# A change to a kernel

A Trainium2 kernel in Tile. Each change is traced through the code before it is run; then its result is given, and at the end why.

## The inputs

From the reference program:

~~~python
D_MODEL = 2048
BATCH = 1
SEQ = 256
DEPTH = 2
N_A_LAYERS = DEPTH // 2
N_B_LAYERS = DEPTH - N_A_LAYERS
CONV_WIDTH = 31
HEAD_DIM = 128
N_HEADS = D_MODEL // HEAD_DIM
N_KV_HEADS = 4
GROUP = N_HEADS // N_KV_HEADS
WINDOWS = (128, 512, 2048)
DILATIONS = (1, 4, 16)
BLOCK = 128
PAD_UNIT = math.lcm(*DILATIONS) * BLOCK
ROPE_THETA = 500000.0
ROT_DIM = HEAD_DIM // 4
D_FF = 4 * D_MODEL
NORM_EPS = 1e-6
LN_EPS = 1e-5
kernel_name = "yoco_conformer_dilated_hybrid"
_drawn_inputs = setup_inputs
def setup_inputs(seed: int = 0) -> dict:
    key = jax.random.key(seed)
    ks = jax.random.split(key, 20)
    D = D_MODEL
    f32 = jnp.float32
    def nrm(k, shape, scale):
        return jax.random.normal(k, shape, f32) * scale
    return {
        "x": nrm(ks[0], (BATCH, SEQ, D), 1.0),
        "norm_mix": 1.0 + nrm(ks[1], (DEPTH, D), 0.01),
        "norm_mlp": 1.0 + nrm(ks[2], (DEPTH, D), 0.01),
        "conv_w_in": nrm(ks[3], (N_A_LAYERS, D, 2 * D), D ** -0.5),
        "conv_b_in": nrm(ks[4], (N_A_LAYERS, 2 * D), 0.02),
        "conv_w_dw": nrm(ks[5], (N_A_LAYERS, CONV_WIDTH, D), CONV_WIDTH ** -0.5),
        "conv_b_dw": nrm(ks[6], (N_A_LAYERS, D), 0.02),
        "conv_ln_g": 1.0 + nrm(ks[7], (N_A_LAYERS, D), 0.01),
        "conv_ln_b": nrm(ks[8], (N_A_LAYERS, D), 0.02),
        "conv_w_out": nrm(ks[9], (N_A_LAYERS, D, D), D ** -0.5),
        "conv_b_out": nrm(ks[10], (N_A_LAYERS, D), 0.02),
        "kv_norm": 1.0 + nrm(ks[11], (D,), 0.01),
        "w_kv": nrm(ks[12], (D, 2 * N_KV_HEADS * HEAD_DIM), D ** -0.5),
        "attn_w_q": nrm(ks[13], (N_B_LAYERS, D, N_HEADS * HEAD_DIM), D ** -0.5),
        "attn_w_o": nrm(ks[14], (N_B_LAYERS, N_HEADS * HEAD_DIM, D), (N_HEADS * HEAD_DIM) ** -0.5),
        "mlp_w_in": nrm(ks[15], (DEPTH, D, D_FF), D ** -0.5),
        "mlp_w_out": nrm(ks[16], (DEPTH, D_FF, D), D_FF ** -0.5),
        "final_norm": 1.0 + nrm(ks[17], (D,), 0.01),
    }
def setup_inputs(seed=0):
    import zlib
    import numpy as np
    out = dict(_drawn_inputs(seed))
    spreads = {}
    factors = {'norm_mix': 8.0,
     'norm_mlp': 5.094,
     'conv_b_in': 4.06,
     'conv_ln_g': 7.894,
     'conv_ln_b': 4.591,
     'conv_b_out': 2.69,
     'kv_norm': 34.566,
     'final_norm': 32.13,
     'conv_b_dw': 4.216}
    for name, (base, spread) in spreads.items():
        noise = np.random.default_rng([zlib.crc32(name.encode()), seed]).standard_normal(out[name].shape)
        drawn = base * np.exp(spread * noise) if base else spread * noise
        out[name] = __import__('jax').numpy.asarray(drawn.astype(out[name].dtype))
    for name, factor in factors.items():
        out[name] = (out[name] * factor).astype(out[name].dtype)
    return out
~~~

## The kernel

This version passes the check below.

~~~python
import math
from contextlib import ExitStack
import numpy as np
import concourse.bass as bass
import concourse.tile as tile
from concourse import mybir
from concourse.masks import make_identity
from concourse._compat import with_exitstack
F32 = mybir.dt.float32
F32R = mybir.dt.float32r
AF = mybir.ActivationFunctionType
ALU = mybir.AluOpType
AX = mybir.AxisListType
PSUM = bass.MemoryType.PSUM
P = 128
D = 2048
T = 256
KT = D // P
TAPS = 31
HALO = TAPS - 1
HD = 128
NH = 16
NKV = 4
GRP = NH // NKV
ROT = 32
FQ = 4
NORM_EPS = 1e-6
LN_EPS = 1e-5
MASKED = -1.0e30
VEC = ["gm0", "gm1", "gl0", "gl1", "gkv", "gf", "ba", "bg", "bdw", "lng", "lnb", "bout"]
VCOL = {n: i * KT for i, n in enumerate(VEC)}
WDW = len(VEC) * KT
NVEC = WDW + KT * TAPS
LOOK = 4
RAWS = 3
N0 = 4
LAST = 13
S1_PLAIN = {0, 1, 2, 3, 4, 5, 11, 28}
POOL_LO = (set(range(39)) - {28}) | set(range(183, 202, 2))
SLOTS = 8
PIECES = [(6, 1), (5, 2)]
PE_TAPS = {15: (18, [(6, 1)])}
DIAGS = {11: [15]}
Y_SPLIT = {0: 2, 1: 9, 2: 16}
SHIFT = 10
CENTER = {12: [0, 3, 7], 13: [1, 2, 5, 6], 14: [4, 12, 13], 15: [8, 9, 10, 11, 14, 15]}
AHEAD = {13: 31, 14: 34, 15: 34}
@with_exitstack
def decoder_kernel(ctx, tc, xT, vec, rope, mask, w_in, w_out, w_k, w_v, w_q, w_o, m_in, m_out, out):
    nc = tc.nc
    pool = lambda name, bufs, **kw: ctx.enter_context(tc.tile_pool(name=name, bufs=bufs, **kw))
    const = pool("const", 1)
    wp = pool("wp", RAWS + 2 * LOOK)
    actp = pool("actp", 32)
    tp = pool("tp", 7)
    sp = pool("sp", 4)
    psp = pool("psp", 8, space=PSUM)
    order = []
    for c in range(KT):
        order += [(w_in[c], 2 * c not in S1_PLAIN), (w_in[KT + c], 2 * c + 1 not in S1_PLAIN)]
    order += [(w_out[f], True) for f in range(KT)]
    def mlp_order(layer):
        o = []
        for q in range(FQ):
            o += [(m_in[layer, q * KT + f], True) for f in range(KT)]
            o += [(m_out[layer, q, f], True) for f in range(KT)]
        return o
    order += mlp_order(0)
    order += [(w_k[i], True) for i in range(NKV)] + [(w_v[i], True) for i in range(4)]
    order += [(w_q[i], True) for i in range(NH)] + [(w_o[i], True) for i in range(KT)]
    order += mlp_order(1)
    raws, ready = [], []
    n_used = [0]
    live, ROOM = {True: 0, False: 0}, {True: RAWS, False: 4}
    def load():
        while len(raws) < min(len(order), n_used[0] + LOOK + RAWS):
            i = len(raws)
            src, split = order[i]
            if live[split] == ROOM[split]:
                break
            live[split] += 1
            raw = wp.tile([P, D], F32, name="raw", tag="w")
            if i == 0:
                for j in range(2):
                    nc.sync.dma_start(out=raw[:, j * D // 2:(j + 1) * D // 2], in_=src[:, j * D // 2:(j + 1) * D // 2])
                    nc.sync.dma_start(out=h[:, 4 * j + 4:4 * j + 8, :], in_=xT[:, 4 * j + 4:4 * j + 8, :])
            else:
                nc.sync.dma_start(out=raw, in_=src)
            raws.append(raw)
    def free(split):
        live[split] -= 1
        load()
    def split_upto(n):
        while len(ready) < min(len(order), n):
            load()
            i = len(ready)
            if i == len(raws):
                break
            raw = raws[i]
            if not order[i][1]:
                ready.append((raw, None))
                continue
            hi = wp.tile([P, D], F32R, name="hi", tag="w")
            lo = wp.tile([P, D], F32R, name="lo", tag="w")
            nc.scalar.copy(out=hi, in_=raw)
            eng = nc.gpsimd if i in POOL_LO else nc.vector
            eng.tensor_tensor(out=lo, in0=raw, in1=hi.bitcast(F32), op=ALU.subtract)
            ready.append((hi, lo))
            free(True)
    def take():
        split_upto(n_used[0] + 1)
        w = ready[n_used[0]]
        n_used[0] += 1
        return w
    def refill():
        split_upto(n_used[0] + LOOK)
    vecs = const.tile([P, NVEC], F32, name="vecs")
    nc.scalar.dma_start(out=vecs[:, :KT], in_=vec[:, :KT])
    h = const.tile([P, KT, T], F32, name="h")
    nc.sync.dma_start(out=h[:, 0:4, :], in_=xT[:, 0:4, :])
    ROOM[False] = 1
    load()
    nc.sync.dma_start(out=h[:, 12:16, :], in_=xT[:, 12:16, :])
    ROOM[False] = 4
    load()
    nc.sync.dma_start(out=vecs[:, KT:], in_=vec[:, KT:])
    nc.scalar.preload_act_table(AF.Sigmoid)
    ones_d = const.tile([P, P], F32, name="ones_d")
    nc.gpsimd.memset(ones_d, 1.0 / D)
    ident = const.tile([P, P], F32, name="ident")
    make_identity(nc, ident)
    neg_half = const.tile([P, 2], F32, name="neg_half")
    nc.gpsimd.memset(neg_half, -0.5)
    def col(name, f):
        c = VCOL[name] + f
        return vecs[:, c:c + 1]
    def tap(c, j):
        i = WDW + c * TAPS + j
        return vecs[:, i:i + 1]
    def ps_tile():
        return psp.tile([P, 512], F32, name="ps")
    def tmp():
        return tp.tile([P, T], F32, name="t")
    def product(ps, w, acts, ks):
        hi, lo = w
        for k in ks:
            wh, wl = hi[:, k * P:(k + 1) * P], lo[:, k * P:(k + 1) * P]
            a = acts[k]
            nc.tensor.matmul(ps, lhsT=wh, rhs=a.rearrange("p i t -> p (i t)"), start=k == 0, stop=False)
            nc.tensor.matmul(ps[:, :T], lhsT=wl, rhs=a[:, 0, :], start=False, stop=k == KT - 1)
    def joined(dst, ps):
        nc.scalar.copy(out=dst, in_=ps[:, T:])
        nc.vector.tensor_tensor(out=dst, in0=ps[:, :T], in1=dst, op=ALU.add)
    def product3(ps, w, acts, ks):
        hi, lo = w
        for k in ks:
            wh, wl = hi[:, k * P:(k + 1) * P], lo[:, k * P:(k + 1) * P]
            a = acts[k]
            nc.tensor.matmul(ps, lhsT=wh, rhs=a[:, 0, :], start=k == 0, stop=False)
            nc.tensor.matmul(ps, lhsT=wh, rhs=a[:, 1, :], start=False, stop=False)
            nc.tensor.matmul(ps, lhsT=wl, rhs=a[:, 0, :], start=False, stop=k == KT - 1)
    def plain_product(ps, w, act_of, ks):
        for k in ks:
            nc.tensor.matmul(ps, lhsT=w[:, k * P:(k + 1) * P], rhs=act_of(k), start=k == 0, stop=k == KT - 1)
    def act_tile(dtype=F32R):
        return actp.tile([P, 2, T], dtype, name="act")
    def split_into(a, src):
        nc.scalar.copy(out=a[:, 0, :], in_=src)
        nc.vector.tensor_tensor(out=a[:, 1, :], in0=src, in1=a[:, 0, :].bitcast(F32), op=ALU.subtract)
    def scaled_split(f, gain):
        a = act_tile()
        nc.scalar.activation(out=a[:, 0, :], in_=h[:, f, :], func=AF.Copy, scale=col(gain, f))
        nc.vector.scalar_tensor_tensor(
            out=a[:, 1, :], in0=h[:, f, :], scalar=col(gain, f), in1=a[:, 0, :].bitcast(F32),
            op0=ALU.mult, op1=ALU.subtract)
        return a
    def col_sums(st, s, first, last):
        for b in range(2):
            nc.tensor.matmul(st[:, b:b + 1], lhsT=s[:, b * P:(b + 1) * P], rhs=ones_d[:, 0:1],
                             start=first and b == 0, stop=last and b == 1, skip_group_check=True)
    def inv_root(ms):
        rc = sp.tile([P, 2], F32, name="rc")
        nc.gpsimd.tensor_tensor(out=rc, in0=ms, in1=neg_half, op=ALU.pow)
        return rc
    def spread(pb, rc):
        for b in range(2):
            nc.tensor.transpose(out=pb[:, b * P:(b + 1) * P], in_=rc[:, b:b + 1].broadcast_to([P, P]), identity=ident)
    class Rms:
        def __init__(self, by_pool=0):
            self.sums = []
            self.n = 0
            self.by_pool = by_pool
        def add(self, f):
            s = tmp()
            nc.scalar.activation(out=s, in_=h[:, f, :], func=AF.Square)
            if self.n in (0, self.by_pool, KT - 1):
                self.sums.append(s)
            else:
                eng = nc.gpsimd if self.n < self.by_pool else nc.vector
                eng.tensor_tensor(out=self.sums[-1], in0=self.sums[-1], in1=s, op=ALU.add)
            self.n += 1
        def columns(self):
            st = ps_tile()
            for i, s in enumerate(self.sums):
                col_sums(st, s, i == 0, i == len(self.sums) - 1)
            ms = sp.tile([P, 2], F32, name="ms")
            nc.vector.tensor_scalar(out=ms, in0=st[:, 0:2], scalar1=NORM_EPS, scalar2=None, op0=ALU.add)
            self.rc = inv_root(ms)
            return self.rc
        def rows(self):
            pb = ps_tile()
            spread(pb, self.rc)
            rb = tmp()
            nc.scalar.copy(out=rb, in_=pb[:, :T])
            return rb
    with ExitStack() as s1:
        prodp = s1.enter_context(tc.tile_pool(name="prodp", bufs=3))
        up = s1.enter_context(tc.tile_pool(name="up", bufs=1))
        ys = [act_tile(F32) for _ in range(KT // 2)]
        y_of = lambda k: ys[k // 2][:, k % 2, :]
        y_hl = []
        us = [up.tile([P, HALO + T], F32, name=f"u{i}") for i in range(2)]
        for u in us:
            nc.vector.memset(u[:, :HALO], 0.0)
        ones_s = up.tile([P, P], F32, name="ones_s")
        nc.gpsimd.memset(ones_s, 1.0 / (SHIFT * P))
        accs = [ps_tile() for _ in range(2)]
        rms = Rms(by_pool=9)
        for k in range(KT):
            with tc.high_priority(40):
                nc.vector.tensor_scalar(out=y_of(k), in0=h[:, k, :], scalar1=col("gm0", k), scalar2=None, op0=ALU.mult)
            rms.add(k)
        vs = []
        v_of = lambda c: vs[c // 2][:, c % 2, :]
        def conv(c, u):
            n_pe, pieces = PE_TAPS.get(c, (0, PIECES))
            j = 0
            pd = None
            if n_pe:
                pd = ps_tile()
                for i in range(n_pe):
                    nc.tensor.matmul(pd[:, :T], lhsT=diags[c][i], rhs=u[:, i:i + T],
                                     start=i == 0, stop=i == n_pe - 1)
                j = n_pe
            bufs, refills = [], []
            carry = 2
            def slot(buf, i):
                return buf[:, i // 2, :, i % 2]
            def scaled(buf, slots):
                nonlocal j
                for i in slots:
                    nc.scalar.activation(out=slot(buf, i), in_=u[:, j:j + T], func=AF.Copy, scale=tap(c, j))
                    j += 1
            for n, m in pieces:
                buf = prodp.tile([P, SLOTS // 2, T, 2], F32, name="prod")
                scaled(buf, range(carry, carry + n))
                if m:
                    room = slice(carry + m, carry + 2 * m)
                    for i in range(carry, carry + m):
                        nc.gpsimd.tensor_tensor(out=slot(buf, i), in0=slot(buf, i), in1=slot(buf, i + m), op=ALU.add)
                    refills.append((buf, range(SLOTS)[room]))
                bufs.append((buf, carry + n))
                carry = 1
            for buf, slots in refills:
                scaled(buf, slots)
            last = bufs[0][0]
            for i, j in enumerate(range(j, TAPS)):
                a = accs[i % 2][:, :T]
                x = u[:, j:j + T]
                if i == 0:
                    nc.vector.tensor_scalar(out=a, in0=x, scalar1=tap(c, j), scalar2=col("bdw", c),
                                            op0=ALU.mult, op1=ALU.add)
                elif i == 1:
                    nc.vector.tensor_scalar(out=a, in0=x, scalar1=tap(c, j), scalar2=None, op0=ALU.mult)
                else:
                    nc.vector.scalar_tensor_tensor(out=a if j < TAPS - 2 else slot(last, i % 2), in0=x,
                                                   scalar=tap(c, j), in1=a, op0=ALU.mult, op1=ALU.add)
            if c % 2 == 0:
                vs.append(act_tile(F32))
            for i, (buf, n) in enumerate(bufs):
                dst = slot(bufs[i + 1][0], 0) if i + 1 < len(bufs) else v_of(c)
                nc.vector.tensor_reduce(out=dst, in_=buf[:, :n // 2].rearrange("p j t i -> p t j i"), axis=AX.XY,
                                        op=ALU.add)
            if n_pe:
                nc.vector.tensor_tensor(out=v_of(c), in0=pd[:, :T], in1=v_of(c), op=ALU.add)
        rb, diags = None, {}
        def s1_product(c, mid=None):
            ps = ps_tile()
            hi, lo = take()
            if lo is None:
                for k in range(KT):
                    if mid is not None and k in mid:
                        mid[k]()
                    plain_product(ps[:, :T], hi, y_of, [k])
                free(False)
            else:
                product3(ps[:, :T], (hi, lo), y_hl, range(KT))
            return ps[:, :T]
        pmean = None
        shift = None
        centered = []
        def center(c):
            nc.vector.tensor_tensor(out=v_of(c), in0=v_of(c), in1=shift, op=ALU.subtract)
            s = tmp()
            nc.scalar.activation(out=s, in_=v_of(c), func=AF.Square)
            centered.append((c, s))
        def statistics():
            while centered:
                c, s = centered.pop(0)
                if c >= SHIFT:
                    col_sums(st[:, 2:4], v_of(c), False, c == KT - 1)
                col_sums(st, s, c == 0, c == KT - 1)
        split_upto(2)
        for c in range(KT):
            if c == 0:
                pa = s1_product(0)
                rbs = []
                pg = s1_product(0, {2: rms.columns, 6: lambda: rbs.append(rms.rows())})
                rb = rbs[0]
                for k in range(KT):
                    nc.vector.tensor_tensor(out=y_of(k), in0=y_of(k), in1=rb, op=ALU.mult)
                ta, tg = tmp(), tmp()
                nc.vector.tensor_tensor(out=tg, in0=pg, in1=rb, op=ALU.mult)
                nc.vector.tensor_tensor(out=ta, in0=pa, in1=rb, op=ALU.mult)
                pa, pg = ta, tg
            else:
                pa = s1_product(c)
                statistics()
                pg = s1_product(c)
            sig = tmp()
            u = us[c % 2]
            with tc.high_priority(300):
                nc.scalar.activation(out=sig, in_=pg, func=AF.Sigmoid, bias=col("bg", c))
                nc.vector.scalar_tensor_tensor(out=u[:, HALO:], in0=pa, scalar=col("ba", c), in1=sig,
                                               op0=ALU.add, op1=ALU.mult)
            for k in range(len(y_hl), Y_SPLIT.get(c, 0)):
                a = act_tile()
                split_into(a, y_of(k))
                y_hl.append(a)
            split_upto(AHEAD.get(c, 2 * c + 6))
            conv(c, u)
            if c == KT - 1:
                tc.keep_in_program_order(nc.scalar.preload_act_table(AF.Silu))
            for t in DIAGS.get(c, []):
                diags[t] = []
                for i in range(PE_TAPS[t][0]):
                    if i % 4 == 0:
                        d = act_tile(F32).rearrange("p i (j t) -> p (i j) t", j=2)
                    nc.scalar.activation(out=d[:, i % 4, :], in_=ident, func=AF.Copy, scale=tap(t, i))
                    diags[t].append(d[:, i % 4, :])
            if 2 <= c <= SHIFT + 1:
                if pmean is None:
                    pmean = ps_tile()
                nc.tensor.matmul(pmean[:, :T], lhsT=ones_s, rhs=v_of(c - 2), start=c == 2, stop=c == SHIFT + 1)
            if c == SHIFT + 1:
                shift = pmean[:, :T]
                st = ps_tile()
            for i in CENTER.get(c, []):
                center(i)
        statistics()
        mu = sp.tile([P, 2], F32, name="mu", bufs=1)
        nc.vector.tensor_copy(out=mu, in_=st[:, 2:4])
        mu2 = sp.tile([P, 2], F32, name="mu2", bufs=1)
        nc.vector.tensor_tensor(out=mu2, in0=mu, in1=mu, op=ALU.mult)
        var = sp.tile([P, 2], F32, name="var", bufs=1)
        nc.vector.scalar_tensor_tensor(out=var, in0=st[:, 0:2], scalar=LN_EPS, in1=mu2, op0=ALU.add, op1=ALU.subtract)
        rc = inv_root(var)
        nm = sp.tile([P, 2], F32, name="nm", bufs=1)
        nc.vector.scalar_tensor_tensor(out=nm, in0=mu, scalar=-1.0, in1=rc, op0=ALU.mult, op1=ALU.mult)
        pb = ps_tile()
        spread(pb, rc)
        spread(pb[:, T:], nm)
        norm = pb.rearrange("p (i t) -> p i t", i=2)
    act2 = pool("act2", 8)
    kvp = pool("kvp", 1)
    ropes = kvp.tile([ROT, 2, T], F32, name="ropes")
    masks = kvp.tile([P, 2, T], F32, name="masks")
    n_act = [0]
    def act_tile(dtype=F32R):
        n_act[0] += 1
        return (act2 if n_act[0] % 5 == 0 else actp).tile([P, 2, T], dtype, name="act")
    acts = []
    for c in range(KT):
        z = tmp()
        nc.vector.tensor_tensor(out=z, in0=v_of(c), in1=norm[:, 0, :], op=ALU.mult)
        nc.vector.tensor_tensor(out=z, in0=z, in1=norm[:, 1, :], op=ALU.add)
        s = ps_tile()[:, :T]
        nc.scalar.activation(out=s, in_=z, func=AF.Silu, scale=col("lng", c), bias=col("lnb", c))
        a = act_tile()
        split_into(a, s)
        acts.append(a)
        if c == 4:
            split_upto(35)
        if c == 8:
            split_upto(36)
    def add_bias_residual(f, ps):
        nc.vector.scalar_tensor_tensor(out=h[:, f, :], in0=ps[:, T:], scalar=col("bout", f), in1=h[:, f, :],
                                       op0=ALU.add, op1=ALU.add)
        nc.vector.tensor_tensor(out=h[:, f, :], in0=ps[:, :T], in1=h[:, f, :], op=ALU.add)
    def add_residual(f, ps):
        for half in (ps[:, T:], ps[:, :T]):
            nc.vector.tensor_tensor(out=h[:, f, :], in0=half, in1=h[:, f, :], op=ALU.add)
    def project(acts, add, gain, steps, last):
        nxt, rms = [], Rms()
        def finish(f, w, ps, ks):
            product(ps, w, acts, ks)
            add(f, ps)
            nxt.append(scaled_split(f, gain))
            rms.add(f)
        ws = [take() for _ in range(N0)]
        pss = [ps_tile() for _ in range(N0)]
        for k in steps:
            if callable(k):
                k()
                continue
            for w, ps in zip(ws, pss):
                product(ps, w, acts, [k])
        for f in range(N0):
            finish(f, ws[f], pss[f], range(last, KT))
            split_upto(n_used[0] + LOOK - N0 + f + 1)
        for f in range(N0, KT):
            finish(f, take(), ps_tile(), range(KT))
            refill()
        return nxt, rms
    def mlp(acts, rms, done, ends=False):
        rb = None
        for q in range(FQ):
            hid, waiting = [], []
            def finish(ps):
                r = tmp()
                joined(r, ps)
                nc.vector.scalar_tensor_tensor(out=r, in0=r, scalar=0.0, in1=rb, op0=ALU.max, op1=ALU.mult)
                s = tmp()
                nc.scalar.activation(out=s, in_=r, func=AF.Square)
                a = act_tile()
                split_into(a, s)
                hid.append(a)
            for f in range(KT):
                ps = ps_tile()
                product(ps, take(), acts, range(KT))
                waiting.append(ps)
                if q == 0 and f == 0:
                    rms.columns()
                else:
                    if rb is None:
                        rb = rms.rows()
                    while waiting:
                        finish(waiting.pop(0))
                refill()
            for f in range(KT):
                ps = ps_tile()
                if ends and q == FQ - 1 and f == KT - 1:
                    ps2, chunk = ps_tile(), take()
                    for m, p, i in ((0, ps, slice(0, 2)), (1, ps2[:, :T], slice(0, 1))):
                        w = chunk[m]
                        for k in range(KT):
                            nc.tensor.matmul(p, lhsT=w[:, k * P:(k + 1) * P],
                                             rhs=hid[k][:, i, :].rearrange("p i t -> p (i t)"),
                                             start=k == 0, stop=k == KT - 1)
                    add_residual(f, ps)
                    nc.vector.tensor_tensor(out=h[:, f, :], in0=ps2[:, :T], in1=h[:, f, :], op=ALU.add)
                else:
                    product(ps, take(), hid, range(KT))
                    add_residual(f, ps)
                if q == FQ - 1:
                    done(f)
                refill()
    acts, rms = project(acts, add_bias_residual, "gl0", range(LAST), LAST)
    nc.sync.dma_start(out=ropes, in_=rope)
    nc.sync.dma_start(out=masks, in_=mask)
    nxt, rms_kv = [], Rms()
    def done_mlp0(f):
        nxt.append(scaled_split(f, "gkv"))
        rms_kv.add(f)
    mlp(acts, rms, done_mlp0)
    def rotate(dst, src):
        sh = ps_tile()[:ROT, :T]
        nc.vector.stream_shuffle(sh, src[0:ROT, :], [(i + ROT // 2) % ROT for i in range(ROT)])
        nc.vector.tensor_tensor(out=sh, in0=sh, in1=ropes[:, 1, :], op=ALU.mult)
        nc.vector.tensor_tensor(out=dst[0:ROT, :], in0=src[0:ROT, :], in1=ropes[:, 0, :], op=ALU.mult)
        nc.vector.tensor_tensor(out=dst[0:ROT, :], in0=sh, in1=dst[0:ROT, :], op=ALU.add)
    kv_acts, acts = nxt, []
    ks = kvp.tile([P, NKV, T], F32, name="ks")
    vv = kvp.tile([P, 2, NKV * HD], F32, name="vv")
    rb = None
    waiting = []
    for g in range(NKV):
        ps = ps_tile()
        product(ps, take(), kv_acts, range(KT))
        waiting.append((g, ps))
        if g == 0:
            rc = rms_kv.columns()
        else:
            if rb is None:
                rb = rms_kv.rows()
            while waiting:
                i, ps = waiting.pop(0)
                joined(ks[:, i, :], ps)
                nc.vector.tensor_tensor(out=ks[:, i, :], in0=ks[:, i, :], in1=rb, op=ALU.mult)
                rotate(ks[:, i, :], ks[:, i, :])
        refill()
        acts += [scaled_split(2 * g + i, "gm1") for i in range(2)]
    pv = [ps_tile(), ps_tile()]
    for i in range(4):
        hi, lo = take()
        for kk in range(4):
            k = 4 * i + kk
            vh, vl = hi[:, kk * 512:(kk + 1) * 512], lo[:, kk * 512:(kk + 1) * 512]
            for b in range(2):
                ah, al = (kv_acts[k][:, j, b * P:(b + 1) * P] for j in range(2))
                nc.tensor.matmul(pv[b], lhsT=ah, rhs=vh, start=k == 0, stop=False)
                nc.tensor.matmul(pv[b], lhsT=ah, rhs=vl, start=False, stop=False)
                nc.tensor.matmul(pv[b], lhsT=al, rhs=vh, start=False, stop=k == KT - 1)
        refill()
        acts += [scaled_split(8 + 2 * i + j, "gm1") for j in range(2)]
    for b in range(2):
        nc.scalar.activation(out=vv[:, b, :], in_=pv[b], func=AF.Copy, scale=rc[:, b:b + 1])
    qs = sp.tile([P, 2], F32, name="qs", bufs=1)
    nc.vector.tensor_scalar(out=qs, in0=rc, scalar1=1.0 / math.sqrt(HD), scalar2=None, op0=ALU.mult)
    NP = NH // 2
    q_of, pr_of, heads = {}, {}, []
    def scores(p):
        k = ks[:, 2 * p // GRP, :]
        q = q_of.pop(p)
        mx = sp.tile([P, 4], F32, name="mx")
        ls = sp.tile([P, 4], F32, name="ls")
        rl = sp.tile([P, 4], F32, name="rl")
        prs = []
        for b in (1, 0):
            n = P * (b + 1)
            ps = ps_tile()
            for j in range(2):
                nc.tensor.matmul(ps[:, j * n:(j + 1) * n], lhsT=q[:, j, b * P:(b + 1) * P], rhs=k[:, :n],
                                 start=True, stop=True)
            pr = act_tile(F32)
            nc.vector.scalar_tensor_tensor(
                out=pr[:, :, :n], in0=ps[:, :2 * n].rearrange("p (j t) -> p j t", j=2), scalar=qs[:, b:b + 1],
                in1=masks[:, b:b + 1, :n].broadcast_to([P, 2, n]), op0=ALU.mult, op1=ALU.add)
            nc.vector.tensor_reduce(out=mx[:, 2 * b:2 * b + 2], in_=pr[:, :, :n], axis=AX.X, op=ALU.max, negate=True)
            for j in range(2):
                i = 2 * b + j
                nc.scalar.activation(out=pr[:, j, :n], in_=pr[:, j, :n], func=AF.Exp, bias=mx[:, i:i + 1],
                                     accum_out=ls[:, i:i + 1])
            nc.vector.reciprocal(out=rl[:, 2 * b:2 * b + 2], in_=ls[:, 2 * b:2 * b + 2])
            for j in range(2):
                i = 2 * b + j
                nc.scalar.activation(out=pr[:, j, :n], in_=pr[:, j, :n], func=AF.Copy, scale=rl[:, i:i + 1])
            prs.append(pr)
        pr_of[p] = prs
    def flip(p):
        pr1, pr0 = pr_of[p]
        ps0, ps1 = ps_tile(), ps_tile()
        for j in range(2):
            nc.tensor.transpose(out=ps1[:, j * P:(j + 1) * P], in_=pr1[:, j, P:T], identity=ident)
        for j in range(2):
            nc.tensor.transpose(out=ps0[:, j * T + P:(j + 1) * T], in_=pr1[:, j, 0:P], identity=ident)
            nc.tensor.transpose(out=ps0[:, j * T:j * T + P], in_=pr0[:, j, 0:P], identity=ident)
        pt0, pt1 = act_tile(F32), tp.tile([P, 2, P], F32, name="pt1", tag="t")
        nc.scalar.copy(out=pt1, in_=ps1[:, :T].rearrange("p (j t) -> p j t", j=2))
        nc.scalar.copy(out=pt0, in_=ps0.rearrange("p (j t) -> p j t", j=2))
        pr_of[p] = pt0, pt1
    def mix(p):
        g = 2 * p // GRP
        pt0, pt1 = pr_of.pop(p)
        v0, v1 = (vv[:, b, g * HD:(g + 1) * HD] for b in range(2))
        po = ps_tile().rearrange("p (j t) -> p j t", j=2)
        nc.tensor.matmul(po, lhsT=v0, rhs=pt0, start=True, stop=False, skip_group_check=True)
        nc.tensor.matmul(po[:, :, P:T], lhsT=v1, rhs=pt1, start=False, stop=True, skip_group_check=True)
        for j in range(2):
            a = act_tile()
            split_into(a, po[:, j, :])
            heads.append(a)
    for i in range(NH):
        p = i // 2
        if i % 2 == 0:
            q_of[p] = act_tile(F32)
        ps = ps_tile()
        product3(ps[:, :T], take(), acts, range(KT))
        q = q_of[p][:, i % 2, :]
        nc.scalar.copy(out=q, in_=ps[:, :T])
        rotate(q, ps[:, :T])
        if i % 2 == 0:
            if p >= 2:
                flip(p - 2)
            if p >= 1:
                scores(p - 1)
        elif p >= 2:
            mix(p - 2)
        refill()
    steps = list(range(LAST))
    for k, do in ((12, lambda: mix(NP - 1)), (9, lambda: flip(NP - 1)), (5, lambda: mix(NP - 2)),
                  (2, lambda: flip(NP - 2)), (1, lambda: scores(NP - 1))):
        steps.insert(k, do)
    acts, rms = project(heads, add_residual, "gl1", steps, LAST)
    rms_f = Rms()
    def done_mlp1(f):
        rms_f.add(f)
        nc.scalar.activation(out=h[:, f, :], in_=h[:, f, :], func=AF.Copy, scale=col("gf", f))
    mlp(acts, rms, done_mlp1, True)
    rms_f.columns()
    pb = ps_tile()
    spread(pb, rms_f.rc)
    rb = pb[:, :T]
    f = 0
    for n in (1, 3, 4, 4, 3, 1):
        nc.vector.tensor_tensor(out=h[:, f:f + n, :], in0=h[:, f:f + n, :],
                                in1=rb.unsqueeze(1).broadcast_to([P, n, T]), op=ALU.mult)
        nc.sync.dma_start(out=out[:, f:f + n, :], in_=h[:, f:f + n, :])
        f += n
def rope_rows():
    inv = (500000.0 ** (-np.arange(0, ROT, 2, dtype=np.float32) / np.float32(ROT))).astype(np.float32)
    ang = (np.arange(T, dtype=np.float32)[:, None] * inv[None, :]).astype(np.float32)
    c, s = np.cos(ang).T, np.sin(ang).T
    return np.stack([np.concatenate([c, c]), np.concatenate([-s, s])], axis=1).astype(np.float32)
def branch_counts():
    q, k = np.arange(T)[:, None], np.arange(T)[None, :]
    d = q - k
    n = np.zeros((T, T), np.int64)
    for win, dil in zip((128, 512, 2048), (1, 4, 16)):
        n += (d >= 0) & (d % dil == 0) & (d // dil <= win // dil)
    m = np.where(n > 0, np.log(np.maximum(n, 1)), MASKED).astype(np.float32)
    return np.ascontiguousarray(m.reshape(2, P, T).transpose(1, 0, 2))
def chunks(w):
    k, n = w.shape
    return np.ascontiguousarray(w.reshape(k // P, P, n // P, P).transpose(2, 1, 0, 3)).reshape(n // P, P, k)
def kernel(**inputs):
    import concourse.bacc as bacc
    from concourse.bass_utils import run_bass_kernel_spmd
    a = {k: np.asarray(v) for k, v in inputs.items()}
    by_part = lambda v: np.asarray(v).reshape(KT, P).T
    vec = [a["norm_mix"][0], a["norm_mix"][1], a["norm_mlp"][0], a["norm_mlp"][1], a["kv_norm"], a["final_norm"],
           a["conv_b_in"][0, :D], a["conv_b_in"][0, D:], a["conv_b_dw"][0], a["conv_ln_g"][0], a["conv_ln_b"][0],
           a["conv_b_out"][0]]
    vec = [by_part(v) for v in vec]
    vec.append(a["conv_w_dw"][0].reshape(TAPS, KT, P).transpose(2, 1, 0).reshape(P, KT * TAPS))
    kvd = NKV * HD
    arrays = {
        "xT": np.ascontiguousarray(a["x"][0].T.reshape(KT, P, T).transpose(1, 0, 2)),
        "vec": np.ascontiguousarray(np.concatenate(vec, axis=1)),
        "rope": rope_rows(),
        "mask": branch_counts(),
        "w_in": chunks(a["conv_w_in"][0]),
        "w_out": chunks(a["conv_w_out"][0]),
        "w_k": chunks(a["w_kv"][:, :kvd]),
        "w_v": np.ascontiguousarray(a["w_kv"][:, kvd:].reshape(4, 4, P, kvd).transpose(0, 2, 1, 3)).reshape(4, P, 4 * kvd),
        "w_q": chunks(a["attn_w_q"][0]),
        "w_o": chunks(a["attn_w_o"][0]),
        "m_in": np.stack([chunks(w) for w in a["mlp_w_in"]]),
        "m_out": np.stack([np.stack([chunks(w[q * D:(q + 1) * D]) for q in range(FQ)]) for w in a["mlp_w_out"]]),
    }
    nc = bacc.Bacc("TRN2", target_bir_lowering=False, num_devices=1)
    args = [nc.dram_tensor(f"in_{k}", v.shape, F32, kind="ExternalInput").ap() for k, v in arrays.items()]
    out = nc.dram_tensor("out_0", (P, KT, T), F32, kind="ExternalOutput").ap()
    with tile.TileContext(nc, schedule_with_timeline_sim=True) as tc:
        decoder_kernel(tc, *args, out)
    r = run_bass_kernel_spmd(nc, [{f"in_{k}": v for k, v in arrays.items()}], core_ids=[0])
    o = np.asarray(r.results[0]["out_0"])
    return np.ascontiguousarray(o.transpose(2, 1, 0)).reshape(1, T, D)
~~~

## The check

Each version is built for the chip and then run in the instruction-level simulator with its race detector on. The run must end, and the outputs must be finite and agree with the reference within bounds. A version can fail by a data race, a semaphore race, a deadlock, NaN or inf, wrong values, a read of memory that it has not written, or a refusal by the build. The simulator fills memory that was never written with NaN and refuses most reads of bytes that still belong to an earlier tile. Tile gives a tile its slot at its first write; tiles of one tag take their slots in the order in which the code first writes them, while other ready work may be reordered; a deadlock over slots is found when the kernel is built.

## Change 1, to the kernel above

~~~diff
--- before.py
+++ after.py
@@ -34,12 +34,12 @@
 LOOK = 4
 RAWS = 3
 N0 = 4
-LAST = 13
+LAST = 11
 S1_PLAIN = {0, 1, 2, 3, 4, 5, 11, 28}
-POOL_LO = (set(range(39)) - {28}) | set(range(183, 202, 2))
+POOL_LO = (set(range(36)) - {28}) | set(range(187, 204))
 SLOTS = 8
 PIECES = [(6, 1), (5, 2)]
-PE_TAPS = {15: (18, [(6, 1)])}
+PE_TAPS = {15: (16, [(6, 0)])}
 DIAGS = {11: [15]}
 Y_SPLIT = {0: 2, 1: 9, 2: 16}
 SHIFT = 10
@@ -57,7 +57,8 @@
     psp = pool("psp", 8, space=PSUM)
     order = []
     for c in range(KT):
-        order += [(w_in[c], 2 * c not in S1_PLAIN), (w_in[KT + c], 2 * c + 1 not in S1_PLAIN)]
+        pair = [w_in[c], w_in[KT + c]] if c == 0 else [w_in[KT + c], w_in[c]]
+        order += [(w, 2 * c + i not in S1_PLAIN) for i, w in enumerate(pair)]
     order += [(w_out[f], True) for f in range(KT)]
     def mlp_order(layer):
         o = []
@@ -81,9 +82,11 @@
             live[split] += 1
             raw = wp.tile([P, D], F32, name="raw", tag="w")
             if i == 0:
-                for j in range(2):
-                    nc.sync.dma_start(out=raw[:, j * D // 2:(j + 1) * D // 2], in_=src[:, j * D // 2:(j + 1) * D // 2])
-                    nc.sync.dma_start(out=h[:, 4 * j + 4:4 * j + 8, :], in_=xT[:, 4 * j + 4:4 * j + 8, :])
+                for j in range(4):
+                    part = slice(j * D // 4, (j + 1) * D // 4)
+                    nc.sync.dma_start(out=raw[:, part], in_=src[:, part])
+                    for f in range(4 * j + 2, min(4 * j + 6, KT), 2):
+                        nc.sync.dma_start(out=h[:, f:f + 2, :], in_=xT[:, f:f + 2, :])
             else:
                 nc.sync.dma_start(out=raw, in_=src)
             raws.append(raw)
@@ -117,10 +120,9 @@
     vecs = const.tile([P, NVEC], F32, name="vecs")
     nc.scalar.dma_start(out=vecs[:, :KT], in_=vec[:, :KT])
     h = const.tile([P, KT, T], F32, name="h")
-    nc.sync.dma_start(out=h[:, 0:4, :], in_=xT[:, 0:4, :])
+    nc.sync.dma_start(out=h[:, 0:2, :], in_=xT[:, 0:2, :])
     ROOM[False] = 1
     load()
-    nc.sync.dma_start(out=h[:, 12:16, :], in_=xT[:, 12:16, :])
     ROOM[False] = 4
     load()
     nc.sync.dma_start(out=vecs[:, KT:], in_=vec[:, KT:])
@@ -141,12 +143,14 @@
         return psp.tile([P, 512], F32, name="ps")
     def tmp():
         return tp.tile([P, T], F32, name="t")
-    def product(ps, w, acts, ks):
+    def product(ps, w, acts, ks, in_order=False):
         hi, lo = w
         for k in ks:
             wh, wl = hi[:, k * P:(k + 1) * P], lo[:, k * P:(k + 1) * P]
             a = acts[k]
-            nc.tensor.matmul(ps, lhsT=wh, rhs=a.rearrange("p i t -> p (i t)"), start=k == 0, stop=False)
+            mm = nc.tensor.matmul(ps, lhsT=wh, rhs=a.rearrange("p i t -> p (i t)"), start=k == 0, stop=False)
+            if in_order:
+                tc.keep_in_program_order(mm)
             nc.tensor.matmul(ps[:, :T], lhsT=wl, rhs=a[:, 0, :], start=False, stop=k == KT - 1)
     def joined(dst, ps):
         nc.scalar.copy(out=dst, in_=ps[:, T:])
@@ -186,23 +190,21 @@
         for b in range(2):
             nc.tensor.transpose(out=pb[:, b * P:(b + 1) * P], in_=rc[:, b:b + 1].broadcast_to([P, P]), identity=ident)
     class Rms:
-        def __init__(self, by_pool=0):
-            self.sums = []
+        def __init__(self):
+            self.acc = tmp()
             self.n = 0
-            self.by_pool = by_pool
         def add(self, f):
-            s = tmp()
+            self.n += 1
+            s = self.acc if self.n == 1 else tmp()
             nc.scalar.activation(out=s, in_=h[:, f, :], func=AF.Square)
-            if self.n in (0, self.by_pool, KT - 1):
-                self.sums.append(s)
-            else:
-                eng = nc.gpsimd if self.n < self.by_pool else nc.vector
-                eng.tensor_tensor(out=self.sums[-1], in0=self.sums[-1], in1=s, op=ALU.add)
-            self.n += 1
+            if self.n == KT:
+                self.last = s
+            elif self.n > 1:
+                nc.vector.tensor_tensor(out=self.acc, in0=self.acc, in1=s, op=ALU.add)
         def columns(self):
             st = ps_tile()
-            for i, s in enumerate(self.sums):
-                col_sums(st, s, i == 0, i == len(self.sums) - 1)
+            col_sums(st, self.acc, True, False)
+            col_sums(st, self.last, False, True)
             ms = sp.tile([P, 2], F32, name="ms")
             nc.vector.tensor_scalar(out=ms, in0=st[:, 0:2], scalar1=NORM_EPS, scalar2=None, op0=ALU.add)
             self.rc = inv_root(ms)
@@ -225,7 +227,7 @@
         ones_s = up.tile([P, P], F32, name="ones_s")
         nc.gpsimd.memset(ones_s, 1.0 / (SHIFT * P))
         accs = [ps_tile() for _ in range(2)]
-        rms = Rms(by_pool=9)
+        rms = Rms()
         for k in range(KT):
             with tc.high_priority(40):
                 nc.vector.tensor_scalar(out=y_of(k), in0=h[:, k, :], scalar1=col("gm0", k), scalar2=None, op0=ALU.mult)
@@ -315,7 +317,7 @@
             if c == 0:
                 pa = s1_product(0)
                 rbs = []
-                pg = s1_product(0, {2: rms.columns, 6: lambda: rbs.append(rms.rows())})
+                pg = s1_product(0, {6: rms.columns, 10: lambda: rbs.append(rms.rows())})
                 rb = rbs[0]
                 for k in range(KT):
                     nc.vector.tensor_tensor(out=y_of(k), in0=y_of(k), in1=rb, op=ALU.mult)
@@ -324,9 +326,9 @@
                 nc.vector.tensor_tensor(out=ta, in0=pa, in1=rb, op=ALU.mult)
                 pa, pg = ta, tg
             else:
+                pg = s1_product(c)
                 pa = s1_product(c)
                 statistics()
-                pg = s1_product(c)
             sig = tmp()
             u = us[c % 2]
             with tc.high_priority(300):
@@ -384,7 +386,7 @@
         z = tmp()
         nc.vector.tensor_tensor(out=z, in0=v_of(c), in1=norm[:, 0, :], op=ALU.mult)
         nc.vector.tensor_tensor(out=z, in0=z, in1=norm[:, 1, :], op=ALU.add)
-        s = ps_tile()[:, :T]
+        s = tmp()
         nc.scalar.activation(out=s, in_=z, func=AF.Silu, scale=col("lng", c), bias=col("lnb", c))
         a = act_tile()
         split_into(a, s)
@@ -403,7 +405,7 @@
     def project(acts, add, gain, steps, last):
         nxt, rms = [], Rms()
         def finish(f, w, ps, ks):
-            product(ps, w, acts, ks)
+            product(ps, w, acts, ks, in_order=f < N0)
             add(f, ps)
             nxt.append(scaled_split(f, gain))
             rms.add(f)
@@ -414,10 +416,11 @@
                 k()
                 continue
             for w, ps in zip(ws, pss):
-                product(ps, w, acts, [k])
+                product(ps, w, acts, [k], in_order=True)
         for f in range(N0):
             finish(f, ws[f], pss[f], range(last, KT))
-            split_upto(n_used[0] + LOOK - N0 + f + 1)
+            with tc.high_priority(60):
+                split_upto(n_used[0] + LOOK - N0 + f + 1)
         for f in range(N0, KT):
             finish(f, take(), ps_tile(), range(KT))
             refill()
@@ -544,7 +547,8 @@
             nc.vector.reciprocal(out=rl[:, 2 * b:2 * b + 2], in_=ls[:, 2 * b:2 * b + 2])
             for j in range(2):
                 i = 2 * b + j
-                nc.scalar.activation(out=pr[:, j, :n], in_=pr[:, j, :n], func=AF.Copy, scale=rl[:, i:i + 1])
+                nc.vector.tensor_scalar(out=pr[:, j, :n], in0=pr[:, j, :n], scalar1=rl[:, i:i + 1], scalar2=None,
+                                        op0=ALU.mult)
             prs.append(pr)
         pr_of[p] = prs
     def flip(p):
@@ -588,7 +592,7 @@
             mix(p - 2)
         refill()
     steps = list(range(LAST))
-    for k, do in ((12, lambda: mix(NP - 1)), (9, lambda: flip(NP - 1)), (5, lambda: mix(NP - 2)),
+    for k, do in ((8, lambda: mix(NP - 1)), (5, lambda: flip(NP - 1)), (4, lambda: mix(NP - 2)),
                   (2, lambda: flip(NP - 2)), (1, lambda: scores(NP - 1))):
         steps.insert(k, do)
     acts, rms = project(heads, add_residual, "gl1", steps, LAST)
~~~

### Trace

1. Inventory of the diff, in order.
   - `LAST` 13→11: `steps` and the tail ranges in `project`.
   - `POOL_LO`: which `lo` subtractions run on GpSimd.
   - `PE_TAPS`: channel block 15 gets 16 PE taps and pieces `(6, 0)`.
   - `order`: the gate chunk comes first for c≥1.
   - `load()`: the first chunk is loaded in quarters, interleaved with `h` pairs; separate `h[0:4]` and `h[12:16]` loads change.
   - `product`: gains `in_order`.
   - `Rms`: one accumulator plus `last`, tag "t".
   - Stage 1: mid hooks at 6/10; `pg` before `pa`; `statistics()` after both.
   - Silu output: PSUM bank → `tmp()`.
   - `project`: pinned matmuls, `high_priority(60)` on splits.
   - `scores`: scaling on VectorE.
   - `steps`: new insertion positions.

2. Is all of `h` still loaded? `h[:, 0:2]` comes first. For i==0: j=0 gives f=2,4; j=1 gives 6,8; j=2 gives 10,12; j=3 has `range(14, 16, 2)`, giving 14. Blocks 0–15 are covered once. `raw` quarters are 512 columns each, 0 to 2048. `h` exists before `load()`. `ROOM[False] = 1` stops the first call after chunk 0, as chunk 1 is also plain. Covered.

3. Do weights still match their consumers? For c=0 the order is a, gate and the code takes `pa`, then `pg`. For c≥1 it is gate, a and the code takes `pg`, then `pa`. Flags stay with positions: 2..5 plain, 11 is now block 5's value half, 28 is block 14's gate. Each plain branch calls `free(False)` as its index is taken, so the sequence of loads and slots in `wp` is unchanged. Position 6 is the first split one; `Y_SPLIT[2]` = 16 has filled `y_hl`. Biases follow names (`bg` with `pg`, `ba` with `pa`), so the swap is consistent.

4. Convolution of block 15. `n_pe`=16 covers taps 0–15. `scaled(buf, range(2, 8))` covers 16–21. With m=0 no Pool add and no refill occur, and `bufs` records (buf, 8). The vector loop has j=22..30, i=0..8. j=29 has i=7 and writes slot 1 from `accs[1]`; j=30 has i=8 and writes slot 0 from `accs[0]`. Slots 0–7 are all written before `buf[:, :4]` is reduced. 16+6+9=31 taps, and the bias enters at i=0. Nothing unwritten is summed.

5. Diagonals: 16 taps need 4 act tiles rather than 5. Can `actp` (32) deadlock? At c=11, `ys` 8 + `y_hl` 16 + `vs` 6 + 4 = 34. Two diagonal tiles, and `vs[6]` behind them, wait for `ys`, freed by chunk 28. That product is at c=14, now `pg`. Its operands are `ys` and raw weights; its bank needs `pa`/`pg` of block 12 consumed by the write of `u` for c=12, which waits on conv 10's reads, not on `vs[6]`. Banks then: `accs` 2, `pmean` 1, `st` 1, two old products, two new: 8. The chain ends, so no cycle forms.

6. `statistics()` moved later. At c=13 it flushes 0, 3, 7: block 0 still goes first and carries `start`, clearing the bank's bits; columns 2:4 are first used by later blocks. Block 15 is last in `CENTER[15]`, with `stop`. Squares held: at most 6 at c=15, with `sig` released by the `u` write, against 7 slots. The group order holds.

7. `Rms`: n=1 writes `acc` directly; n=2..15 add into it; n=16 sets `last`. `columns()` sums both into `st`, `start` only on the first b=0 matmul. b=1 finds its column's bit cleared and overwrites, as the Trainium skill's PSUM page describes for a single `first_mm` per bank. `tmp()` in `__init__` takes no slot before the first write, so an accumulator created early does not occupy "t" during `steps`. At most `acc`, `last`, `rb`, `ta`, `tg`, `sig` are live: 6 of 7. All 16 squares are counted.

8. Hooks at k=6 and 10 in block 0 write other banks (`st`, `pb`) between the `pg` matmuls; `rbs[0]` is filled before use, since 10 < 16.

9. Silu: `s = tmp()` is [P, 256] F32 in SBUF, and `split_into` reads it whole. `z` and `s` per trip use two of 7 slots and free after the split. The bank pressure falls.

10. `steps` by hand, insertions applied from the back: 0, scores7, 1, flip6, 2, 3, mix6, 4, flip7, 5, 6, 7, mix7, 8, 9, 10. Does flip6 have `pr_of[6]`? `scores(6)` ran at i=14. flip7 follows scores7 and mix7 follows flip7. Heads 0–11 exist after `mix(5)` at i=15, and the steps read at most head 10. `finish` then uses 11..15, with mix6 and mix7 having appended 12–15. Each accumulation has k=0 once and stops at 15. The order of act-tile creation is unchanged.

11. Banks in `project`: `pss` 4, leaving 4 for scores (2), flips (2) and mix (1), each drained by ScalarE or VectorE. For the first project, `norm` takes one and dies with the last `z`.

12. Could `keep_in_program_order` create a cycle? It pins hi matmuls to code order. Each operand (weights by `take()`, heads by the mix calls) is written earlier in code, and each bank they need is claimed by the k=0 matmul of its chunk. The split after `finish(f)` needs pair f, whose matmuls precede it in code; priority 60 alters preference only. Executing in code order satisfies every dependency here. The method is already called on a ScalarE instruction; its exact builder behaviour for matmuls is not printed.

13. `nc.vector.tensor_scalar` in `scores`: in-place, exact overlap, F32 SBUF with a `[P, 1]` pointer `rl`, a legal form. `rl` columns 2b..2b+1 are written by `reciprocal` just before; Tile orders the same-engine read. Same value as the ScalarE copy.

14. `POOL_LO`: 28 is plain and unused. Positions 187–203 (q 187–199, o 200–203) use SBUF operands only, so GpSimd meets no PSUM.

15. Weighing: the riskiest access is the pinned matmul stream in the second `project`, whose inputs are all produced earlier in code, closed by the step order in item 10. The next is the slot wait on `ys` behind the diagonals, closed by the independence of chunk 28. No fault is found; a pass is forecast, with a build-time deadlock as the main residual risk.

Verdict before the run: it passes the check (chance of passing: 86 in 100).

### Result

The version passed the check.

## Why change 1 passed

A near version deadlocked:

~~~text
DeadlockException: Deadlock detected!
Tile hi_2814 (needed by I-2816, InstTensorCopy from kernel.py::108) is waiting for a slot of tag 'w' of pool 'wp' (bufs=11); all of that tag's slots are held by hi_2295, hi_2301, hi_2605, hi_2643, lo_2296, lo_2302, lo_2606, lo_2644, raw_2305, raw_2609, raw_2647.
If the tiles on a line above must be live at the same time, raise bufs= for their tag or give some of them another tag.
  line 658, in kernel: with tile.TileContext(nc, schedule_with_timeline_sim=True) as tc:
~~~

From that version to this one:

~~~diff
--- before.py
+++ after.py
@@ -149,8 +149,8 @@
             wh, wl = hi[:, k * P:(k + 1) * P], lo[:, k * P:(k + 1) * P]
             a = acts[k]
-            for mm in (nc.tensor.matmul(ps, lhsT=wh, rhs=a.rearrange("p i t -> p (i t)"), start=k == 0, stop=False),
-                       nc.tensor.matmul(ps[:, :T], lhsT=wl, rhs=a[:, 0, :], start=False, stop=k == KT - 1)):
-                if in_order:
-                    tc.keep_in_program_order(mm)
+            mm = nc.tensor.matmul(ps, lhsT=wh, rhs=a.rearrange("p i t -> p (i t)"), start=k == 0, stop=False)
+            if in_order:
+                tc.keep_in_program_order(mm)
+            nc.tensor.matmul(ps[:, :T], lhsT=wl, rhs=a[:, 0, :], start=False, stop=k == KT - 1)
     def joined(dst, ps):
         nc.scalar.copy(out=dst, in_=ps[:, T:])
~~~

The change broke most easily in `product`, where `project` now pins matmuls for its first `N0` = 4 chunks. Those pairs hold 8 of the 11 slots of tag 'w', and `RAWS` = 3 raw tiles hold the rest. Chunk 36 can be split only after two of those pairs' slots are released; in code order pair 32 comes first, and `finish(0, …)` contains its last reads.

The near version pinned both matmuls of each step. Its message lists four hi, four lo and three raw tiles, with hi_2814 waiting. Chunks 32 and 33 are split together by `AHEAD`, 34 and 35 at `c == 4` and `c == 8`; the id gaps fit, so hi_2814 is likely chunk 36 in the first `project`.

The passing version pins only the `wh` matmul: `tc.keep_in_program_order(mm)`. The `wl` matmul, which includes each pair's last read at k = 15, has no pin call of its own. The printed differences between the versions are that pin on `wl` and the moment of the call on `wh`, which comes before `wl` is created in the passing version and after it in the near one; the cycle lies in these pins. The message does not name the instruction that failed to release a pair, and the pin's exact rule is not printed, so the full cycle stays open. The message shows where the build stuck: a tile needs a free slot, and all 11 were held; the pairs and raw tiles fill the tag in both versions, so what decides is whether the pins let the matmuls that read them run.

The trace in hindsight. The forecast was right, but step 12, which decided it, did not reach what separates the two versions. Step 12's argument, "Executing in code order satisfies every dependency here", would clear the near version as well, since its `wl` matmuls also stand in code order; it did not look at when the pin is called on each matmul. It also rested on a method whose behaviour it admitted "is not printed". Step 15 put the main pinning risk in the second `project`; the near version's ids point, likely, to the first. Recounts hold: 16 + 6 + 9 = 31 taps, 8 + 16 + 6 + 4 = 34 act tiles, and the `steps` order. The pass settles the doubt about a deadlock at build for this version; nothing about the chip follows.

To carry over. When matmuls are pinned in program order while the pairs they read fill a pool's tag, count the slots that tag must release and call the pin on each matmul right after creating it, before the next matmul is created; order in the code alone did not clear the near version.
